# A change to a kernel

A Trainium2 kernel in Tile. Each change is traced through the code before it is run; then its result is given, and at the end why.

## The inputs

From the reference program:

~~~python
D_MODEL = 1024
BATCH = 1
SEQ = 256
DEPTH = 2
N_GROUPS = 4
GROUP_WIDTH = D_MODEL // N_GROUPS
D_MIX = N_GROUPS * GROUP_WIDTH
HEAD_DIM = 64
CHUNK = 64
EPS = 1e-6
MASK_VALUE = -1e30
MIN_POS = 1e-30
HA = GROUP_WIDTH // HEAD_DIM
DK_A = HEAD_DIM
DV_A = HEAD_DIM
HB = GROUP_WIDTH // HEAD_DIM
DK_B = HEAD_DIM // 2
DV_B = HEAD_DIM
GLA_GATE_RANK = 16
GLA_GATE_NORMALIZER = 16.0
HC = GROUP_WIDTH // HEAD_DIM
MLA_Q_RANK = 256
MLA_KV_RANK = 128
MLA_NOPE = 64
MLA_ROPE = 32
MLA_V = HEAD_DIM
ROPE_THETA = 10000.0
Q_BLOCK = 128
HD = GROUP_WIDTH // HEAD_DIM
DK_D = HEAD_DIM
DV_D = HEAD_DIM
GDN_CONV = 4
D_FF = 2816
FFN_CONV = 3
IN_SPLITS = (
    HA * DK_A, HA * DK_A, HA * DV_A, HA * DV_A,
    HB * DK_B, HB * DK_B, HB * DV_B, GLA_GATE_RANK, HB * DV_B,
    MLA_Q_RANK, MLA_KV_RANK, MLA_ROPE,
    HD * DK_D, HD * DK_D, HD * DV_D, HD, HD, HD * DV_D,
)
D_IN = sum(IN_SPLITS)
N_HEADS_A = 4
N_HEADS_B = 4
N_HEADS_C = 4
N_HEADS_D = 4
N_KV_D = 2
IDX_HEADS = 8
def setup_inputs(seed=0):
    out = dict(first_inputs(seed))
    for name, value in second_inputs(seed + 1).items():
        if name != "x":
            out[name + "_2"] = value
    return out
def setup_inputs(seed=0):
    import zlib
    import numpy as np
    out = dict(_drawn_inputs(seed))
    spreads = {}
    factors = {'lambda_k1_2': 4.733,
     'lambda_q2_2': 3.273,
     'lambda_k2_2': 3.541,
     'diff_subln_2': 46.564,
     'sinks_2': 32.013,
     'norm_post_mix_2': 4.28,
     'norm_pre_mlp_2': 4.3,
     'norm_post_mlp_2': 14.652,
     'b_forget_2': 26.36}
    for name, (base, spread) in spreads.items():
        noise = np.random.default_rng([zlib.crc32(name.encode()), seed]).standard_normal(out[name].shape)
        drawn = base * np.exp(spread * noise) if base else spread * noise
        out[name] = jnp.asarray(drawn.astype(out[name].dtype))
    for name, factor in factors.items():
        out[name] = (out[name] * factor).astype(out[name].dtype)
    return out
~~~

## The kernel

This version passes the check below. Parts that the changes do not touch are left out, as marked.

~~~python
import math
from contextlib import ExitStack
import numpy as np
import concourse.bass as bass
import concourse.tile as tile
from concourse import mybir
from concourse._compat import with_exitstack
F = mybir.dt.float32
FR = mybir.dt.float32r
BF = mybir.dt.bfloat16
I32 = mybir.dt.int32
U8 = mybir.dt.uint8
AF = mybir.ActivationFunctionType
OP = mybir.AluOpType
AX = mybir.AxisListType
PSUM = bass.MemoryType.PSUM
D = 1024
S = 256
FF1 = 2816
FF2 = 4096
EPS = 1e-6
NEG = -1e30
ORDER1 = (6, 7, 4, 5, 0, 1, 2, 3)
ORDER2 = (0, 1, 4, 5, 2, 3, 6, 7)
LEVELS = (32, 16, 8, 4, 2, 1)
WMAX = 1088
LOOK = 2
RAW = 3
SPLIT = {"mix": ("asv", ""), "ffn": ("asv", "")}
NPOOL = 2
TAIL = 3
MIXW = (3256, 3404)
def host_constants():
    P = np.arange(128)
    i, j = P[:, None], P[None, :]
    c = {}
    c["ident"] = np.eye(128)
    c["upper"] = np.concatenate([(i <= j), np.ones((128, 128))], 1)
    c["after"] = (i > j)
    m1 = -1.0 * np.concatenate([(i // 2 == j // 2) & (i > j), (i // 2 == j // 2) & (i < j)], 1)
    ms = []
    for s in (2, 4, 8, 16, 32, 64):
        ms.append((i // (2 * s) == j // (2 * s)) & (i // s % 2 == 1) & (j // s % 2 == 0))
    c["causal"] = np.where(j <= i, 0.0, NEG)
    scan = np.ones((128, 256))
    scan[:, ::64] = 0.0
    c["scan"] = scan
    inv1 = (10000.0 ** (-np.arange(0, 32, 2, dtype=np.float64) / 32)).astype(np.float32)
    ang = (np.arange(S, dtype=np.float32)[:, None] * inv1[None]).astype(np.float32).astype(np.float64)
    ang = ang.reshape(2, 128, 16).transpose(1, 0, 2)
    c["cos1"] = np.concatenate([np.cos(ang), np.cos(ang)], 2).reshape(128, 64)
    c["sin1"] = np.concatenate([-np.sin(ang), np.sin(ang)], 2).reshape(128, 64)
    off, n = {}, 0
    for k, v in c.items():
        off[k] = (n, v.shape[1])
        n += v.shape[1]
    f32 = np.concatenate([np.asarray(v, np.float32) for v in c.values()], 1)
    lm = []
    for s in LEVELS:
        jj = np.arange(64)
        lm.append(P[:, None] // s == 2 * (jj // s)[None])
    cm = np.concatenate([np.eye(128), np.where(j <= i, 0.0, NEG), np.where(j > i, 0.0, NEG), m1] + ms, 1)
    cm = np.concatenate(lm + [cm], 1)
    inv = np.concatenate([10000.0 ** (-np.arange(32) / 32.0), 10000.0 ** (-np.arange(16) / 16.0)])
    return np.ascontiguousarray(f32), np.ascontiguousarray(cm, np.float32), np.ascontiguousarray(inv[None], np.float32), off
CF, CM, CI, COFF = host_constants()
SLOTS = {"d": (("d0", 256, 4), ("d1", 1024, 9), ("d2", 2048, 14)),
         "c": (("c0", 256, 3), ("c1", 1024, 12), ("c2", 2048, 12)),
         "a": (("a0", 256, 2), ("a1", 1024, 7), ("a2", 2048, 10)),
         "b": (("c0", 256, 3), ("c1", 1024, 12), ("c2", 2048, 12)),
         "G": (("g2", 2048, 6),)}
SLOTS["m"] = SLOTS["d"]
SLOTS["e"] = (("c0", 256, 3), ("c1", 1024, 12), ("g2", 2048, 6))
GROUP2 = {"dsa": ("d", "d"), "diff": ("c", "c"), "forg": ("a", "a"), "slid": ("e", "e2")}
SLOTS["e2"] = SLOTS["e"]
PLAN2 = ("dsa", "diff", "forg", "slid")
RUN2 = (0, 1, 0, 2, 3, 0, 1, 2, 3)
STAG = {"d": "d", "m": "d", "c": "c", "b": "c", "a": "a", "e": "e", "e2": "e"}
BANKS = {"m": ("pd", "pa"), "d": ("pd", "pd"), "c": ("pc", "pc"), "a": ("pa", "pa"), "b": ("pa", "pa"), "e": ("pa", "pa"), "e2": ("acc", "acc")}
ACCS = ("acc", "acc", "pa", "pa")
NBANK = {"acc": 2, "pd": 2, "pc": 2, "pa": 2}
def _view(shape):
    names = " ".join("abcd"[:len(shape) - 1])
    return f"p ({names}) -> p {names}"
class K:
    def __init__(self, ctx, tc, a):
        self.tc, self.nc, self.a = tc, tc.nc, a
        e = ctx.enter_context
        self.cst = e(tc.tile_pool(name="cst", bufs=1))
        self.wp = e(tc.tile_pool(name="wp", bufs=1))
        self.xp = e(tc.tile_pool(name="xp", bufs=1))
        self.zp = e(tc.tile_pool(name="zp", bufs=1))
        self.sm = e(tc.tile_pool(name="sm", bufs=4))
        self.ps = e(tc.tile_pool(name="ps", bufs=1, space=PSUM))
        self.units, self.made, self.nexti, self.emitted = [], {}, 0, 0
        self.g, self.turn, self.na, self.npool = "m", False, 0, ()
        nc = self.nc
        cf = self.cst.tile([128, CF.shape[1]], F, name="cf")
        nc.sync.dma_start(cf, a["cf"])
        self.cf = cf
        self.cu = self.cst.tile([128, 64 * len(LEVELS)], U8, name="cu")
        self.cb = self.cst.tile([128, CM.shape[1] - 64 * len(LEVELS)], BF, name="cb")
        self.ident = self.c("ident")
        self.identb = self.cb[:, 0:128]
        self.hpi = self.cst.tile([128, 1], F, name="hpi")
        nc.vector.memset(self.hpi, math.pi / 2)
        self.mhalf = self.cst.tile([128, 8], F, name="mhalf")
        nc.vector.memset(self.mhalf, -0.5)
    def masks(self):
        nc = self.nc
        n = 64 * len(LEVELS)
        for dst, o, w in ((self.cb, n, 704), (self.cb, n + 704, 704), (self.cu, 0, n)):
            t = self.wp.tile([128, WMAX], F, name="raw", bufs=RAW)[:, :w]
            nc.sync.dma_start(t, self.a["cm"][:, o:o + w])
            o = o - n if dst is self.cb else o
            nc.vector.tensor_copy(dst[:, o:o + w], t)
    def c(self, name):
        o, n = COFF[name]
        return self.cf[:, o:o + n]
    def acc(self):
        self.na += 1
        return self.bank(ACCS[self.na % len(ACCS)])
    def bank(self, tag):
        return self.ps.tile([128, 512], F, name=tag, tag=tag, bufs=NBANK[tag])
    def pt(self):
        self.turn = not self.turn
        return self.bank(BANKS[self.g][self.turn])
    def acc4(self):
        return [[self.bank("acc"), self.bank("acc")], [self.bank("pc"), self.bank("pc")]]
    def z(self, shape, name, g=None, dt=F, bufs=None):
        e = 2 if dt == BF else 4
        n = math.prod(shape[1:])
        for tag, size, cnt in SLOTS[g or self.g]:
            if n * e <= size:
                t = self.zp.tile([128, size // e], dt, name=name, tag=tag, bufs=cnt)
                return t[:shape[0], :n].rearrange(_view(shape), **dict(zip("abcd", shape[1:])))
        raise AssertionError(name)
    def s(self, n, name, bufs=None, dt=F):
        return self.sm.tile([128, 8], dt, name=name, tag="s" + STAG[self.g], bufs=24)[:, :n]
    def bc_load(self, ap, n, name, g=None):
        t = self.z([128, n], name, g)
        self.nc.sync.dma_start(t, bass.AP(tensor=ap.tensor, offset=ap.offset, ap=[[0, 128], [1, n]]))
        return t
    def col_load(self, ap, rows, name):
        nc = self.nc
        r = self.z([128, 128], "colraw")
        nc.sync.dma_start(r[:rows], bass.AP(tensor=ap.tensor, offset=ap.offset, ap=[[128, rows], [1, 128]]))
        p = self.pt()
        nc.tensor.transpose(p[:, :rows], r[:rows], self.ident[:rows, :rows])
        t = self.z([128, rows], name)
        nc.scalar.activation(t, p[:, :rows], AF.Copy)
        return t
    def rsq(self, ssq, n, mul, add, name="rs"):
        g = self.nc.gpsimd
        m = self.s(n, "rq_m")
        if isinstance(mul, (list, tuple)):
            w = n // len(mul)
            for i, (mu, ad) in enumerate(zip(mul, add)):
                g.tensor_scalar(m[:, i * w:(i + 1) * w], ssq[:, i * w:(i + 1) * w], mu, ad, op0=OP.mult, op1=OP.add)
        else:
            g.tensor_scalar(m, ssq, mul, add, op0=OP.mult, op1=OP.add)
        return self.pow(m, n, name)
    def pow(self, m, n, name="rs"):
        y = self.s(n, name)
        self.nc.gpsimd.tensor_tensor(y, m, self.mhalf[:, :n], OP.pow)
        return y
    def plan(self, key, ap, rows, nk, c0, n):
        for u in range(rows // (128 * nk)):
            self.units.append((key + (u,), ap, u * 128 * nk, nk, c0, n))
    def emit(self, i):
        key, ap, r0, nk, c0, n = self.units[i]
        nc = self.nc
        ld = ap.shape[-1]
        raw = self.wp.tile([128, WMAX], F, name="raw", bufs=RAW)
        h = self.wp.tile([128, WMAX], FR, name="wh", bufs=LOOK + 1)
        l = self.wp.tile([128, WMAX], FR, name="wl", bufs=LOOK + 1)
        src = bass.AP(tensor=ap.tensor, offset=ap.offset + r0 * ld + c0, ap=[[ld, 128], [128 * ld, nk], [1, n]])
        tot = nk * n
        raw, h, l = raw[:, :tot], h[:, :tot], l[:, :tot]
        nc.sync.dma_start(raw.rearrange("p (k n) -> p k n", n=n), src)
        c, s = SPLIT["mix" if ap.shape[-1] in MIXW else "ffn"]
        if "asv"[i % 3] in c:
            nc.scalar.activation(h, raw, AF.Copy)
        else:
            nc.vector.tensor_copy(h, raw)
        e = nc.gpsimd if "asv"[i % 3] in s or i in self.npool else nc.vector
        e.tensor_tensor(l, raw, h.bitcast(F), OP.subtract)
        self.made[i] = (h.rearrange("p (k n) -> p k n", n=n), l.rearrange("p (k n) -> p k n", n=n))
    def unit(self, key):
        i = self.nexti
        assert self.units[i][0] == key, (self.units[i][0], key)
        for j in range(i, min(i + LOOK + 1, len(self.units))):
            if j >= self.emitted:
                self.emit(j)
                self.emitted = j + 1
        self.nexti += 1
        return self.made.pop(i)
    def mm3(self, out, a, b, first, last):
        (ah, al), (bh, bl) = a, b
        t = self.nc.tensor
        t.matmul(out, ah, bh, start=first, stop=False, skip_group_check=True)
        t.matmul(out, ah, bl, start=False, stop=False, skip_group_check=True)
        t.matmul(out, al, bh, start=False, stop=last, skip_group_check=True)
    def tm(self, xT, *blocks):
        xh, xl = xT
        outs = [self.acc(), self.acc()]
        c = 0
        for key, nk, n in blocks:
            for u in range(8 // nk):
                h, l = self.unit(key + (u,))
                for t in range(2):
                    ts = slice(t * 128, t * 128 + 128)
# ... lines 213 to 217 left out
        return outs
    def fm(self, xT, key, out=None):
        xh, xl = xT
        out = (self.acc() if out is None else out).rearrange("p (f t) -> p f t", f=2)
        for u in range(2):
            h, l = self.unit(key + (u,))
            for f in range(2):
                c = slice(f * 128, f * 128 + 128)
                for k in range(4):
                    kk = 4 * u + k
                    self.mm3(out[:, f], (h[:, k, c], l[:, k, c]), (xh[:, kk], xl[:, kk]), kk == 0 and f == 0, kk == 7)
        return out
    def fm_early(self, xT, key):
        nc = self.nc
        xh, xl = xT
        ps = [self.bank("pd")[:, :256], self.bank("pa")[:, :256]]
        for u in range(2):
            h, l = self.unit(key + (u,))
            for t in range(2):
                ts = slice(t * 128, t * 128 + 128)
# ... lines 238 to 247 left out
    def tsplit(self, src, t, hT, lT, k0, nk):
        nc = self.nc
        for g in range(0, nk, 4):
            n = min(4, nk - g)
            p = self.pt().rearrange("p (k i) -> p k i", k=4)
            for k in range(n):
                nc.tensor.transpose(p[:, k], src[:, (g + k) * 128:(g + k + 1) * 128], self.ident)
            o = (slice(None), slice(k0 + g, k0 + g + n), slice(t * 128, t * 128 + 128))
            nc.scalar.activation(hT[o], p[:, :n], AF.Copy)
            nc.vector.tensor_tensor(lT[o], p[:, :n], hT.bitcast(F)[o], OP.subtract)
    def new_xT(self, name="xT", n=8, bufs=1):
        return (self.xp.tile([128, n, 256], FR, name=name + "h", bufs=bufs),
                self.xp.tile([128, n, 256], FR, name=name + "l", bufs=bufs))
# ... lines 261 to 274 left out
    def halves(self, t):
        return [self.x[t][:, 512 * i:512 * i + 512] for i in range(2)]
    def pre_norm(self, gain, t, xT):
        nc = self.nc
        xs = self.halves(t)
        r = self.sum_sq(*xs)
        for hf in range(2):
            xn = self.z([128, 512], "nxn")
            nc.vector.scalar_tensor_tensor(xn, xs[hf], r, gain[hf], op0=OP.mult, op1=OP.mult)
            self.tsplit(xn, t, xT[0], xT[1], 4 * hf, 4)
    def post_norm(self, accs, gain, t):
        nc = self.nc
        r = self.sum_sq(*accs[t], True)
        ys = []
        for hf in range(2):
            y = self.z([128, 512], "ny")
            nc.vector.tensor_tensor(y, accs[t][hf], gain[hf], OP.mult)
            ys.append(y)
        for y, x in zip(ys, self.halves(t)):
            nc.vector.scalar_tensor_tensor(x, y, r, x, op0=OP.mult, op1=OP.add)
    def norms(self, accs, post, pre):
        xT = None if pre is None else self.new_xT()
        for t in range(2):
            self.g = "da"[t]
            if accs is not None:
                self.post_norm(accs, post, t)
            if pre is not None:
                self.pre_norm(pre, t, xT)
        self.g = "m"
        return xT
    def big_out(self, xT, key, order=range(8)):
        accs = self.acc4()
        steps = [(xT[0][:, kk], xT[1][:, kk], key + (kk, 0)) for kk in order]
        self.down(accs, steps, True, True)
        return accs
    def down(self, accs, steps, first, last):
        n = len(steps)
        tail = min(n, TAIL) if last else 0
# ... lines 313 to 318 left out
        units = [self.unit(s[2]) for s in steps[n - tail:]]
# ... lines 320 to 322 left out
    def down_step(self, accs, t, x, unit, first, last):
        xh, xl = x[:2]
        h, l = unit
        ts = slice(t * 128, t * 128 + 128)
        for hf in range(2):
            q = slice(hf * 512, hf * 512 + 512)
            self.mm3(accs[t][hf], (xh[:, ts], xl[:, ts]), (h[:, 0, q], l[:, 0, q]), first, last)
    @staticmethod
    def weave(*gens):
        gens = list(gens)
        while gens:
            for g in list(gens):
                try:
                    next(g)
                except StopIteration:
                    gens.remove(g)
    @staticmethod
    def phases(gens, order):
        for n, i in enumerate(order):
            if i in order[n + 1:]:
                next(gens[i])
            else:
                for _ in gens[i]:
                    pass
    def mix_out(self, m, t, y):
        self.tsplit(y, t, self.mT[0], self.mT[1], 2 * m, 2)
    def head_norm(self, src, gate, m, t, mul=1.0 / 64, add=EPS):
        nc = self.nc
        sq = self.z([128, 4, 64], "hn_sq")
        nc.scalar.activation(sq, src, AF.Square)
        ssq = self.s(4, "hn_ssq")
        nc.vector.tensor_reduce(ssq, sq, AX.X, OP.add)
        r = self.rsq(ssq, 4, mul, add)
        y = self.z([128, 4, 64], "hn_y")
        nc.vector.tensor_tensor(y, src, r[:, :, None].to_broadcast([128, 4, 64]), OP.mult)
        o = self.z([128, 256], "hn_o")
        nc.vector.tensor_tensor(o, y.rearrange("p a b -> p (a b)"), gate, OP.mult)
        self.mix_out(m, t, o)
    def softmax_av(self, t, scores, v, scale, sinkrow=None, raw=False):
        nc = self.nc
        nk = 128 * (t + 1)
        sums = self.s(4, "sm_sum")
        P = []
# ... lines 366 to 395 left out
    def av(self, t, P, v):
        nc = self.nc
        PT = []
# ... lines 399 to 414 left out
    def causal_mm(self, bv, t, start=True):
        cm = self.cb[:, 128:256]
        self.nc.tensor.matmul(bv[:, :, t * 128:t * 128 + 128], self.identb,
                              cm[:, None, :].to_broadcast([128, 2, 128]), start=start, stop=False,
                              skip_group_check=True)
    def one_head(self, q, dk):
        nc = self.nc
        out = []
        for j in range(2):
            y = self.z([128, 2, 256], "gl_q")
            nc.gpsimd.memset(y, 0.0)
            for c in range(2):
                h = 2 * j + c
                r = slice(h * dk % 128, h * dk % 128 + dk)
                nc.gpsimd.tensor_copy(y[r, c], q[r, h * dk // 128])
            out.append(y)
        return out
    def gla(self, nft, b, qm, k, v, finish, g):
# ... lines 433 to 435 left out
        A = [self.z([128, 4, 128], "gl_a") for _ in range(2)]
# ... lines 437 to 445 left out
        for lv, s in enumerate((128, 64) + LEVELS):
            E = self.z([128, nft, 256], "gl_e", g)
# ... lines 448 to 466 left out
            R = self.z([128, 2, 2, 128], "gl_r", g)
# ... lines 468 to 476 left out
            if s == 128:
# ... lines 478 to 480 left out
                X = self.z([128, 4, 128], "gl_x")
                nc.scalar.activation(X, p.rearrange("p j h i -> p (j h) i"), AF.Copy)
                continue
            M = 64 if s == 64 else 128
# ... lines 485 to 500 left out
        for t in range(2):
# ... lines 502 to 507 left out
            yield
    def mixer_a(self, l, xT):
        nc, a = self.nc, self.a
        self.g = "a"
        pq = self.fm(xT, ("aq", l))
        pf = self.fm(xT, ("af", l))
        sh = [128, 2, 256]
        sg = self.z(sh, "a_t")
        nc.scalar.activation(sg, pq, AF.Tanh, scale=0.5)
        q = self.z(sh, "a_q")
        nc.vector.scalar_tensor_tensor(q, sg, 1.0, pq, op0=OP.add, op1=OP.mult)
        e = self.z(sh, "a_t")
        nc.scalar.activation(e, pf, AF.Abs)
        nc.scalar.activation(e, e, AF.Exp, scale=-1.0)
        nc.scalar.activation(e, e, AF.Ln, bias=1.0)
        f = self.z(sh, "a_t")
        nc.vector.scalar_tensor_tensor(f, pf, 0.0, e, op0=OP.min, op1=OP.subtract)
        k = self.z(sh, "a_k")
        nc.vector.tensor_tensor(k, f, pf, OP.subtract)
        nc.scalar.activation(k, k, AF.Exp)
        if l:
            nc.scalar.activation(f, f, AF.Exp)
            for ft in range(2):
                lb, om = self.lb[:, ft:ft + 1], self.omlb[:, ft:ft + 1]
                nc.vector.tensor_scalar(f[:, ft], f[:, ft], om, lb, op0=OP.mult, op1=OP.add)
                nc.vector.tensor_scalar(k[:, ft], k[:, ft], om, None, op0=OP.mult)
            lo, hi = 2.0 ** -60, 2.0 ** 60
            nc.vector.tensor_scalar(f, f, 1e-30, None, op0=OP.max)
            f2 = self.z(sh, "a_t")
            nc.vector.tensor_scalar(f2, f, hi, 1.0, op0=OP.mult, op1=OP.min)
            nc.vector.tensor_scalar(f, f, lo, None, op0=OP.max)
            nc.scalar.activation(f, f, AF.Ln)
            nc.scalar.activation(f2, f2, AF.Ln)
            nc.vector.tensor_tensor(f, f, f2, OP.add)
        else:
            nc.vector.tensor_scalar(f, f, math.log(1e-30), None, op0=OP.max)
        b = self.z(sh, "a_b")
        for ft in range(2):
            nc.vector.tensor_tensor_scan(b[:, ft], self.c("scan"), f[:, ft], 0.0, OP.mult, OP.add)
        ps = self.tm(xT, (("ag", l), 2, 512))
        v = []
        g = []
        ng = self.half_gain(a["hgrn_norm_g"][l])
        for t in range(2):
            vt = self.z([128, 256], "a_v")
            nc.scalar.activation(vt, ps[t][:, :256], AF.Copy)
            v.append(vt)
            gs = self.z([128, 256], "a_g")
            nc.scalar.activation(gs, ps[t][:, 256:512], AF.Tanh, scale=0.5)
            gv = gs.rearrange("p (h d) -> p h d", h=4)
            nc.vector.scalar_tensor_tensor(gv, gv, 1.0, ng[:, None, :].to_broadcast([128, 4, 64]), op0=OP.add, op1=OP.mult)
            g.append(gs)
        qm = self.one_head(q, 64)
        yield
        self.g = "a"
        self.weave(self.gla(2, b, qm, k, lambda t: v[t], lambda t, o: self.head_norm(o, g[t], 0, t, add=256 * EPS), "G"))
    def mixer_b(self, l, xT):
        nc, a = self.nc, self.a
        self.g = "b"
        p = self.fm(xT, ("bqk", l))
        q = self.z([128, 1, 256], "b_q")
        k = self.z([128, 1, 256], "b_k")
        nc.scalar.activation(q[:, 0], p[:, 0], AF.Copy, scale=32 ** -0.5)
        nc.scalar.activation(k[:, 0], p[:, 1], AF.Copy)
        pv = [self.acc(), self.acc()]
        pc = self.pt()
        xh, xl = xT
        for u in range(2):
            h, lo = self.unit(("bc", l, u))
            for j in range(4):
                self.mm3(pc[:16, :256], (h[:, j, 256:272], lo[:, j, 256:272]), (xh[:, 4 * u + j], xl[:, 4 * u + j]),
                         u + j == 0, u + j == 4)
            for t in range(2):
                ts = slice(t * 128, t * 128 + 128)
                for j in range(4):
                    kk = 4 * u + j
                    self.mm3(pv[t][:, :256], (xh[:, kk, ts], xl[:, kk, ts]), (h[:, j, :256], lo[:, j, :256]), kk == 0, kk == 7)
        for u in range(2):
            h, lo = self.unit(("bg", l, u))
            for t in range(2):
                ts = slice(t * 128, t * 128 + 128)
                for j in range(4):
                    kk = 4 * u + j
                    self.mm3(pv[t][:, 256:512], (xh[:, kk, ts], xl[:, kk, ts]), (h[:, j], lo[:, j]), kk == 0, kk == 7)
        code = self.z([16, 256], "b_code")
        nc.scalar.activation(code, pc[:16, :256], AF.Copy)
        wg = self.z([16, 128], "b_wg")
        nc.sync.dma_start(wg, a["gla_w_gk2"][l])
        bg = self.col_load(a["gla_b_gk"][l], 1, "b_bg")
        pg = self.pt()[:, :256]
        nc.tensor.matmul(pg, wg, code, start=True, stop=True)
        x = self.z([128, 256], "b_x")
        nc.vector.tensor_scalar(x, pg, bg, None, op0=OP.add)
        e = self.z([128, 256], "b_e")
        nc.scalar.activation(e, x, AF.Abs)
        nc.scalar.activation(e, e, AF.Exp, scale=-1.0)
        nc.scalar.activation(e, e, AF.Ln, bias=1.0)
        nc.vector.tensor_scalar(x, x, 0.0, 1.0 / 16, op0=OP.min, op1=OP.mult)
        nc.vector.scalar_tensor_tensor(x, e, -1.0 / 16, x, op0=OP.mult, op1=OP.add)
        b = self.z([128, 1, 256], "b_b")
        nc.vector.tensor_tensor_scan(b[:, 0], self.c("scan"), x, 0.0, OP.mult, OP.add)
        v, g = [], []
        ng = self.half_gain(a["gla_norm_g"][l])
        for t in range(2):
            vt = self.z([128, 256], "a_v")
            nc.scalar.activation(vt, pv[t][:, :256], AF.Copy)
            v.append(vt)
            g.append(self.silu_gate(pv[t][:, 256:512], ng))
        qm = self.one_head(q, 32)
        yield
        self.g = "d"
        self.weave(self.gla(1, b, qm, k, lambda t: v[t], lambda t, o: self.head_norm(o, g[t], 1, t), "d"))
    def half_gain(self, ap):
        r = self.bc_load(ap, 64, "ngain")
        t = self.z([128, 64], "ngain")
        self.nc.gpsimd.tensor_scalar(t, r, 0.5, None, op0=OP.mult)
        return t
    def silu_gate(self, src, ng):
        nc = self.nc
        gs = self.z([128, 256], "a_g")
        nc.scalar.activation(gs, src, AF.Tanh, scale=0.5)
        nc.vector.scalar_tensor_tensor(gs, gs, 1.0, src, op0=OP.add, op1=OP.mult)
        gv = gs.rearrange("p (h d) -> p h d", h=4)
        nc.gpsimd.tensor_tensor(gv, gv, ng[:, None, :].to_broadcast([128, 4, 64]), OP.mult)
        return gs
    def mixer_c(self, l, xT):
        nc, a = self.nc, self.a
        self.g = "c"
# ... lines 636 to 649 left out
        def prep(t):
# ... lines 651 to 698 left out
            yield
        self.weave(prep(0), prep(1))
        yield
        self.g = "c"
# ... lines 703 to 707 left out
        def attend(t):
            def scores(bv, heads):
                self.causal_mm(bv, t)
                for i, h in enumerate(heads):
                    nc.tensor.matmul(bv[:, i], qT[t][:, h], kT[h // 2][:, h % 2, :128 * (t + 1)], start=False,
                                     stop=i == 1, skip_group_check=True)
            o, rs = yield from self.softmax_av(t, scores, lambda h, kt: V[kt][:, h], 96 ** -0.5)
            self.attn_out(o, rs, 2, t)
        self.weave(attend(0), attend(1))
    def attn_out(self, o, rs, m, t):
        y = self.z([128, 256], "hn_o")
        self.nc.vector.tensor_tensor(y.rearrange("p (h d) -> p h d", h=4), o,
                                     rs[:, :, None].to_broadcast([128, 4, 64]), OP.mult)
        self.mix_out(m, t, y)
    def rope(self, out, x, cos, sin, H, half):
        nc = self.nc
        w = 2 * half
        t1 = self.z([128, H * w], "rp1").rearrange("p (h d) -> p h d", h=H)
        t2 = self.z([128, H * w], "rp2").rearrange("p (h d) -> p h d", h=H)
        bcst = lambda c, a0, a1: c[:, None, a0:a1].to_broadcast([128, H, a1 - a0])
        nc.vector.tensor_tensor(t1, x, bcst(cos, 0, w), OP.mult)
        nc.vector.tensor_tensor(t2[:, :, :half], x[:, :, half:], bcst(sin, 0, half), OP.mult)
        nc.vector.tensor_tensor(t2[:, :, half:], x[:, :, :half], bcst(sin, half, w), OP.mult)
        nc.gpsimd.tensor_tensor(out, t1, t2, OP.add)
    def mixer_d(self, l, xT):
# ... lines 733 to 736 left out
        for g, key in enumerate(("dq", "dk", "dv")):
# ... lines 738 to 754 left out
        U, SL = self.c("upper")[:, :128], self.c("after")
        bc4 = lambda x, n: x[:, :, None].to_broadcast([128, 4, n])
        st = [{}, {}]
        def prep(t):
# ... lines 759 to 786 left out
            L = self.z([128, 4, 128], "d_L")
# ... lines 788 to 837 left out
            MT = self.z([128, 4, 128], "d_MT")
            AT = self.z([128, 4, 128], "d_AT")
            o["AT"], o["MT"] = AT, MT
            for par in range(2):
# ... lines 842 to 847 left out
                nc.gpsimd.affine_select(out=MT[:, par::2], in_=MT[:, par::2], pattern=[[0, 2], [1, 128]],
                                        compare_op=OP.is_gt, fill=0.0, base=0, channel_multiplier=-1)
        self.weave(prep(0), prep(1))
        yield
        self.g = "d"
        T, V = [None] * 2, [None] * 2
        m1, ms = self.cb[:, 384:640], self.cb[:, 640:]
        mb = lambda m: m[:, None, :].to_broadcast([128, 4, 128])
        four = lambda: self.pt().rearrange("p (h i) -> p h i", h=4)
        for t in range(2):
            MT = st[t]["MT"]
# ... lines 859 to 867 left out
        for lv in range(6):
            X = [None] * 2
# ... lines 870 to 889 left out
        TV = V
        V = lambda t, h: TV[t][:, h]
# ... lines 892 to 898 left out
        for h in range(4):
            nc.tensor.matmul(po[:, h], st[0]["AT"][:, h], v0[:, h], start=True, stop=True)
        self.head_norm(po, st[0]["gate"], 3, 0)
        kd2 = self.z([128, 4, 2, 64], "d_kd2")
        for i in range(2):
# ... lines 904 to 923 left out
        nc.scalar.activation(v1, pu, AF.Copy)
        po = self.pt()[:, :256].rearrange("p (h d) -> p h d", h=4)
        for h in range(4):
            nc.tensor.matmul(po[:, h], st[1]["qeT"][:, 2 + h // 2], Sp[:, h], start=True, stop=False)
            nc.tensor.matmul(po[:, h], st[1]["AT"][:, h], v1[:, h], start=False, stop=True)
        self.head_norm(po, st[1]["gate"], 3, 1)
    def plan_first(self, l):
        a = self.a
        w = a["w_in"][l]
        for key, nk, c, n in (("dq", 4, 2224, 256), ("dk", 4, 2480, 256), ("dv", 4, 2736, 256), ("dz", 4, 2992, 264),
                              ("aq", 4, 0, 256), ("af", 4, 256, 256), ("ag", 2, 512, 512),
                              ("bqk", 4, 1024, 256), ("bc", 4, 1280, 272), ("bg", 4, 1552, 256),
                              ("c", 2, 1808, 416)):
            self.plan((key, l), w, D, nk, c, n)
        for kk in ORDER1:
            self.plan(("out", l, kk), a["w_out"][l, kk * 128:kk * 128 + 128], 128, 1, 0, D)
        np_ = FF1 // 256
        for p in range(np_ + 1):
            if p < np_:
                self.plan(("gate", l, p), a["ffn_w_gate"][l], D, 4, p * 256, 256)
                self.plan(("up", l, p), a["ffn_w_up"][l], D, 4, p * 256, 256)
            if p:
                self.plan(("down", l, p - 1), a["ffn_w_down"][l, (p - 1) * 256:p * 256], 256, 1, 0, D)
    def first_ffn(self, l, xT):
        nc, a = self.nc, self.a
        cw = self.col_load(a["ffn_conv_w"][l], 66, "f_cw")
        np_ = FF1 // 256
        accs = self.acc4()
        g = {}
        for p in range(np_ + 1):
            if p < np_:
                pg = self.fm(xT, ("gate", l, p), self.pt()) if p else self.fm_early(xT, ("gate", l, p))
                c = self.z([128, 2, 256], "f_c")
                for f in range(2):
                    w = lambda j: cw[:, j * 22 + 2 * p + f:j * 22 + 2 * p + f + 1]
                    nc.scalar.activation(c[:, f], pg[:, f], AF.Copy, scale=w(2))
                    for d in (1, 2):
                        nc.vector.scalar_tensor_tensor(c[:, f, d:], pg[:, f, :256 - d], w(2 - d), c[:, f, d:],
                                                       op0=OP.mult, op1=OP.add)
                nc.scalar.activation(c, c, AF.Gelu_apprx_tanh)
                pu = self.fm(xT, ("up", l, p), self.pt()) if p else self.fm_early(xT, ("up", l, p))
                y = self.z([128, 2, 256], "f_y")
                nc.vector.tensor_tensor(y, c, pu, OP.mult)
                gh = self.z([128, 2, 256], "f_h", dt=FR)
                nc.scalar.activation(gh, y, AF.Copy)
                gl = self.z([128, 2, 256], "f_l", dt=FR)
                nc.vector.tensor_tensor(gl, y, gh.bitcast(F), OP.subtract)
                g[p] = (gh, gl)
            if p and p != np_ - 1:
                self.down(accs, [(g[q][0][:, k], g[q][1][:, k], ("down", l, q, k)) for q in sorted(g) if q < p for k in range(2)],
                          p == 1, p == np_)
                g = {q: v for q, v in g.items() if q >= p}
        return accs
    def gains(self, ap):
        return [self.bc_load(ap[512 * i:512 * i + 512], 512, "gain") for i in range(2)]
    def first_layer(self, l, last):
        nc, a = self.nc, self.a
        xT = self.norms(last[0], last[1], self.gains(a["pre_mix_g"][l]))
        self.mT = self.new_xT("mT")
        self.phases((self.mixer_d(l, xT), self.mixer_a(l, xT), self.mixer_b(l, xT), self.mixer_c(l, xT)), (0, 1, 2, 3, 0, 3, 1, 2))
        self.g = "m"
        g2 = self.gains(a["post_mix_g"][l])
        accs = self.big_out(self.mT, ("out", l), ORDER1)
        xT = self.norms(accs, g2, self.gains(a["pre_ffn_g"][l]))
        g4 = self.gains(a["post_ffn_g"][l])
        return self.first_ffn(l, xT), g4
    def lower_bounds(self):
        nc = self.nc
        r = self.col_load(self.a["hgrn_lb_logits"], 4, "lbr")
# ... lines 993 to 1005 left out
        self.lb = self.cst.tile([128, 2], F, name="lb")
# ... lines 1007 to 1009 left out
        self.omlb = self.cst.tile([128, 2], F, name="omlb")
        nc.vector.tensor_scalar(self.omlb, self.lb, -1.0, 1.0, op0=OP.mult, op1=OP.add)
    def rope_tables(self):
        nc = self.nc
        pi_ = self.z([128, 2], "rt_pi", dt=I32)
        p = self.a["positions_2"]
        nc.sync.dma_start(pi_, bass.AP(tensor=p.tensor, offset=p.offset, ap=[[1, 128], [128, 2]]))
# ... lines 1017 to 1026 left out
        nc.vector.tensor_scalar(k, k2, -12582912.0, None, op0=OP.add)
        c1, c2 = 6.25, 17.0 / 512
        for c in (c1, c2, 2 * math.pi - c1 - c2):
            nc.vector.scalar_tensor_tensor(ang, k, -c, ang, op0=OP.mult, op1=OP.add)
        nc.vector.tensor_scalar(ang, ang, 3.1415925, -3.1415925, op0=OP.min, op1=OP.max)
# ... lines 1032 to 1037 left out
        for w, o, n in ((64, 0, 32), (32, 32, 16)):
            ct = self.cst.tile([128, 2, w], F, name=f"rc{w}")
            st = self.cst.tile([128, 2, w], F, name=f"rs{w}")
# ... lines 1041 to 1044 left out
    def plan_second(self, l):
        a = self.a
        w = a["w_in_2"][l]
        blocks = {"dsa": (("2vi", 2, 512, 512), ("2iw", 2, 1024, 328), ("2qk", 2, 0, 512)),
                  "diff": (("2c", 2, 2124, 512), ("2cv", 4, 2636, 256)),
                  "forg": (("2bq", 4, 1352, 256), ("2bk", 4, 1608, 256), ("2bv", 4, 1864, 260)),
                  "slid": (("2d", 2, 2892, 512),)}
        for mixer in PLAN2:
            for key, nk, c, n in blocks[mixer]:
                self.plan((key, l), w, D, nk, c, n)
        for kk in ORDER2:
            self.plan(("2out", l, kk), a["w_out_2"][l, kk * 128:kk * 128 + 128], 128, 1, 0, D)
        np_ = FF2 // 256
        for p in range(np_ + 1):
            if p < np_:
                self.plan(("2up", l, p), a["w_mlp_up_2"][l], D, 4, p * 256, 256)
            if p:
                self.plan(("2down", l, p - 1), a["w_mlp_down_2"][l, (p - 1) * 256:p * 256], 256, 1, 0, D)
        self.plan(("2pp", l), a["w_ple_proj_2"][l], 256, 1, 0, D)
        for kk in range(8):
            self.plan(("2pg", l, kk), a["w_ple_gate_2"][l, kk * 128:kk * 128 + 128], 128, 1, 0, D)
    def padded(self, w, name):
        out = [self.z([128, 2, 256], name) for _ in range(128 // w)]
        for y in out:
            self.nc.gpsimd.memset(y, 0.0)
        return out
    def pad_copy(self, dst, src, w, ts=slice(None)):
        for c, y in enumerate(dst):
            r = slice(c * w, c * w + w)
            self.nc.scalar.activation(y[r, :, ts], src[r], AF.Copy)
    def heads_T(self, src, n, dst, t):
# ... lines 1076 to 1079 left out
        for g in range(0, n, 2):
# ... lines 1081 to 1083 left out
            if isinstance(y, list):
                self.pad_copy(y, p[:, g:g + m], 128 // len(y), ts)
            else:
                nc.scalar.activation(y[:, :m, ts], p[:, g:g + m], AF.Copy)
    def rope_heads(self, src, H, w, t, name):
        y = self.z([128, H * w], name)
        c, s = self.rt[w]
        self.rope(y.rearrange("p (h d) -> p h d", h=H), src.rearrange("p (h d) -> p h d", h=H), c[:, t], s[:, t], H, w // 2)
        return y
    def dsa(self, l, xT):
        nc = self.nc
        self.g = GROUP2["dsa"][0]
        qT, kT = qkT = [self.padded(64, "2_qz"), self.z([128, 2, 256], "2_qkT")]
        iT = [self.padded(64, "2_iz"), self.padded(64, "2_iz"), self.z([128, 2, 256], "2_iT")]
# ... lines 1098 to 1119 left out
        def choose(t):
# ... lines 1121 to 1123 left out
            for h0 in range(0, 8, per):
# ... lines 1125 to 1131 left out
                for i, h in enumerate(hl):
                    if h0 + i == 0:
                        nc.vector.tensor_scalar(sc, rl[:, i], iw[t][:, h:h + 1], None, op0=OP.mult)
                    else:
                        nc.vector.scalar_tensor_tensor(sc, rl[:, i], iw[t][:, h:h + 1], sc, op0=OP.mult, op1=OP.add)
                yield
            d = sc[:, t * 128:t * 128 + 128]
            nc.vector.tensor_tensor(d, d, self.c("causal"), OP.add)
            for i in range(8):
# ... lines 1141 to 1143 left out
                yield
            sb = self.z([128, 256], "2_sb", dt=BF)[:, :nk]
            nc.vector.tensor_scalar(sb, sc, -2e38, NEG, op0=OP.is_gt, op1=OP.mult)
            sbs[t] = sb
        yield
        self.g = GROUP2["dsa"][1]
        self.weave(choose(0), choose(1))
        def attend(t):
            nk = 128 * (t + 1)
            sb = sbs[t]
            def scores(bv, heads):
                nc.tensor.matmul(bv, self.identb, sb[:, None, :].to_broadcast([128, 2, nk]), start=True, stop=False,
                                 skip_group_check=True)
                self.causal_mm(bv, t, start=False)
                for i, h in enumerate(heads):
                    nc.tensor.matmul(bv[:, i], qT[h % 2][:, h // 2, t * 128:t * 128 + 128], kT[:, h // 2, :nk],
                                     start=False, stop=i == 1, skip_group_check=True)
            o, rs = yield from self.softmax_av(t, scores, lambda h, kt: V[kt][:, h * 64:h * 64 + 64], 64 ** -0.5)
            self.attn_out(o, rs, 0, t)
# ... lines 1163 to 1194 left out
            def scores(bv, heads):
                self.causal_mm(bv, t)
                for i, h in enumerate(heads):
                    f = [x[:, h:h + 1].to_broadcast([128, 128]) for x in lf]
                    nc.tensor.matmul(bv[:, i], f[0], U1[:, :nk], start=False, stop=False, skip_group_check=True)
                    if t:
                        nc.tensor.matmul(bv[:, i, 128:], f[1], U1[:, :128], start=False, stop=False, skip_group_check=True)
                    nc.tensor.matmul(bv[:, i], qT[h % 2][:, h // 2, t * 128:t * 128 + 128], kT[:, h // 2, :nk],
                                     start=False, stop=i == 1, skip_group_check=True)
# ... lines 1204 to 1206 left out
    def differential(self, l, xT):
# ... lines 1208 to 1227 left out
        V = []
# ... lines 1229 to 1237 left out
                def scores(bv, heads):
                    self.causal_mm(bv, t)
                    for i, h in enumerate(heads):
                        hm = 2 * h + m
                        nc.tensor.matmul(bv[:, i], qT[hm % 4][:, hm // 4, t * 128:t * 128 + 128], kT[:, hm // 4, :nk],
                                         start=False, stop=i == 1, skip_group_check=True)
# ... lines 1244 to 1256 left out
    def sliding(self, l, xT):
# ... lines 1258 to 1262 left out
        V = []
# ... lines 1264 to 1280 left out
            def scores(bv, heads):
                self.causal_mm(bv, t)
                if t:
                    nc.tensor.matmul(bv[:, :, :128], self.identb, wm[:, None, :].to_broadcast([128, 2, 128]),
                                     start=False, stop=False, skip_group_check=True)
                for i, h in enumerate(heads):
                    nc.tensor.matmul(bv[:, i], qT[h % 2][:, h // 2, t * 128:t * 128 + 128], kT[:, h // 2, :nk],
                                     start=False, stop=i == 1, skip_group_check=True)
# ... lines 1289 to 1294 left out
    def second_layer(self, l, last):
        nc, a = self.nc, self.a
        xT = self.norms(last[0], last[1], self.gains(a["norm_pre_mix_2"][l]))
        self.mT = self.new_xT("mT")
        mixers = {"dsa": self.dsa, "diff": self.differential, "forg": self.forgetting, "slid": self.sliding}
        self.phases([mixers[m](l, xT) for m in PLAN2], RUN2)
        self.g = "m"
        g2 = self.gains(a["norm_post_mix_2"][l])
        accs = self.big_out(self.mT, ("2out", l), ORDER2)
        xT = self.norms(accs, g2, self.gains(a["norm_pre_mlp_2"][l]))
# ... lines 1305 to 1313 left out
        for p in range(np_ + 1):
            if p < np_:
                pu = self.fm(xT, ("2up", l, p), self.pt()) if p > 1 else self.fm_early(xT, ("2up", l, p))
                r = self.z([128, 2, 256], "f_c")
                nc.scalar.activation(r, pu, AF.Relu)
                y = self.z([128, 2, 256], "f_y")
                nc.scalar.activation(y, r, AF.Square)
                gh = self.z([128, 2, 256], "f_h", dt=FR)
                nc.scalar.activation(gh, y, AF.Copy)
                gl = self.z([128, 2, 256], "f_l", dt=FR)
                nc.vector.tensor_tensor(gl, y, gh.bitcast(F), OP.subtract)
                g[p] = (gh, gl)
# ... lines 1326 to 1339 left out
        xT = self.new_xT("mT")
# ... lines 1341 to 1355 left out
    def run(self, out, layers=(("f", 0), ("f", 1), ("s", 0), ("s", 1))):
        nc = self.nc
        self.x = []
        for t in range(2):
            xt = self.xp.tile([128, D], F, name=f"x{t}")
# ... lines 1361 to 1363 left out
        for b, l in layers:
            (self.plan_first if b == "f" else self.plan_second)(l)
        self.lower_bounds()
        self.rope_tables()
        last = None, None
        for b, l in layers:
            last = (self.first_layer if b == "f" else self.second_layer)(l, last)
        if last[0] is not None:
            self.norms(*last, None)
        for t in range(2):
            nc.sync.dma_start(out[0, t * 128:t * 128 + 128], self.x[t])
@with_exitstack
def tile_hybrid(ctx: ExitStack, tc: tile.TileContext, ins, out, **kw):
    K(ctx, tc, ins).run(out, **kw)
_INS = ['x', 'w_in', 'w_out', 'pre_mix_g', 'post_mix_g', 'pre_ffn_g', 'post_ffn_g', 'hgrn_lb_logits', 'hgrn_norm_g',
# ... lines 1379 to 1383 left out
def kernel(**inputs):
    import concourse.bacc as _bacc
    from concourse.bass_utils import run_bass_kernel_spmd as _run
    nc = _bacc.Bacc("TRN2", target_bir_lowering=False, num_devices=1)
    arrays, aps = {}, {}
    for name in _INS:
        a = np.ascontiguousarray(inputs[name])
        arrays[f"in_{name}_dram"] = a
        aps[name] = nc.dram_tensor(f"in_{name}_dram", a.shape, mybir.dt.from_np(a.dtype), kind="ExternalInput").ap()
    for name, a in (("cf", CF), ("cm", CM), ("ci", CI)):
        arrays[f"in_{name}_dram"] = a
        aps[name] = nc.dram_tensor(f"in_{name}_dram", a.shape, mybir.dt.from_np(a.dtype), kind="ExternalInput").ap()
    out = nc.dram_tensor("out_0_dram", (1, S, D), F, kind="ExternalOutput").ap()
    with tile.TileContext(nc) as tc:
        tile_hybrid(tc, aps, out)
    r = _run(nc, [arrays], core_ids=[0])
    return r.results[0]["out_0_dram"]
~~~

## The check

Each version is built for the chip and then run in the instruction-level simulator with its race detector on. The run must end, and the outputs must be finite and agree with the reference within bounds. A version can fail by a data race, a semaphore race, a deadlock, NaN or inf, wrong values, a read of memory that it has not written, or a refusal by the build. The simulator fills memory that was never written with NaN and refuses most reads of bytes that still belong to an earlier tile. Tile gives a tile its slot at its first write; tiles of one tag take their slots in the order in which the code first writes them, while other ready work may be reordered; a deadlock over slots is found when the kernel is built.

## Change 1, to the kernel above

~~~diff
--- before.py
+++ after.py
@@ -26,6 +26,7 @@
 WMAX = 1088
 LOOK = 2
 RAW = 3
+WB = 3
 SPLIT = {"mix": ("asv", ""), "ffn": ("asv", "")}
 NPOOL = 2
 TAIL = 3
@@ -64,13 +65,13 @@
     inv = np.concatenate([10000.0 ** (-np.arange(32) / 32.0), 10000.0 ** (-np.arange(16) / 16.0)])
     return np.ascontiguousarray(f32), np.ascontiguousarray(cm, np.float32), np.ascontiguousarray(inv[None], np.float32), off
 CF, CM, CI, COFF = host_constants()
-SLOTS = {"d": (("d0", 256, 4), ("d1", 1024, 9), ("d2", 2048, 14)),
-         "c": (("c0", 256, 3), ("c1", 1024, 12), ("c2", 2048, 12)),
-         "a": (("a0", 256, 2), ("a1", 1024, 7), ("a2", 2048, 10)),
-         "b": (("c0", 256, 3), ("c1", 1024, 12), ("c2", 2048, 12)),
+SLOTS = {"d": (("d0", 256, 4), ("d1", 1024, 8), ("d2", 2048, 10)),
+         "c": (("c0", 256, 3), ("c1", 1024, 11), ("c2", 2048, 9)),
+         "a": (("a0", 256, 2), ("a1", 1024, 7), ("a2", 2048, 7)),
+         "b": (("c0", 256, 3), ("c1", 1024, 11), ("c2", 2048, 9)),
          "G": (("g2", 2048, 6),)}
 SLOTS["m"] = SLOTS["d"]
-SLOTS["e"] = (("c0", 256, 3), ("c1", 1024, 12), ("g2", 2048, 6))
+SLOTS["e"] = (("c0", 256, 3), ("c1", 1024, 11), ("g2", 2048, 6))
 GROUP2 = {"dsa": ("d", "d"), "diff": ("c", "c"), "forg": ("a", "a"), "slid": ("e", "e2")}
 SLOTS["e2"] = SLOTS["e"]
 PLAN2 = ("dsa", "diff", "forg", "slid")
@@ -93,6 +94,7 @@
         self.sm = e(tc.tile_pool(name="sm", bufs=4))
         self.ps = e(tc.tile_pool(name="ps", bufs=1, space=PSUM))
         self.units, self.made, self.nexti, self.emitted = [], {}, 0, 0
+        self.tails = set()
         self.g, self.turn, self.na, self.npool = "m", False, 0, ()
         nc = self.nc
         cf = self.cst.tile([128, CF.shape[1]], F, name="cf")
@@ -167,13 +169,17 @@
     def plan(self, key, ap, rows, nk, c0, n):
         for u in range(rows // (128 * nk)):
             self.units.append((key + (u,), ap, u * 128 * nk, nk, c0, n))
+    def tail(self):
+        n = len(self.units)
+        self.tails.update(range(n - TAIL, n))
     def emit(self, i):
         key, ap, r0, nk, c0, n = self.units[i]
         nc = self.nc
         ld = ap.shape[-1]
         raw = self.wp.tile([128, WMAX], F, name="raw", bufs=RAW)
-        h = self.wp.tile([128, WMAX], FR, name="wh", bufs=LOOK + 1)
-        l = self.wp.tile([128, WMAX], FR, name="wl", bufs=LOOK + 1)
+        tag, bufs, w = ("t", TAIL, D) if i in self.tails else ("w", WB, WMAX)
+        h = self.wp.tile([128, w], FR, name="wh", tag=tag + "h", bufs=bufs)
+        l = self.wp.tile([128, w], FR, name="wl", tag=tag + "l", bufs=bufs)
         src = bass.AP(tensor=ap.tensor, offset=ap.offset + r0 * ld + c0, ap=[[ld, 128], [128 * ld, nk], [1, n]])
         tot = nk * n
         raw, h, l = raw[:, :tot], h[:, :tot], l[:, :tot]
@@ -937,6 +943,7 @@
             self.plan((key, l), w, D, nk, c, n)
         for kk in ORDER1:
             self.plan(("out", l, kk), a["w_out"][l, kk * 128:kk * 128 + 128], 128, 1, 0, D)
+        self.tail()
         np_ = FF1 // 256
         for p in range(np_ + 1):
             if p < np_:
@@ -944,6 +951,7 @@
                 self.plan(("up", l, p), a["ffn_w_up"][l], D, 4, p * 256, 256)
             if p:
                 self.plan(("down", l, p - 1), a["ffn_w_down"][l, (p - 1) * 256:p * 256], 256, 1, 0, D)
+        self.tail()
     def first_ffn(self, l, xT):
         nc, a = self.nc, self.a
         cw = self.col_load(a["ffn_conv_w"][l], 66, "f_cw")
@@ -1054,15 +1062,18 @@
                 self.plan((key, l), w, D, nk, c, n)
         for kk in ORDER2:
             self.plan(("2out", l, kk), a["w_out_2"][l, kk * 128:kk * 128 + 128], 128, 1, 0, D)
+        self.tail()
         np_ = FF2 // 256
         for p in range(np_ + 1):
             if p < np_:
                 self.plan(("2up", l, p), a["w_mlp_up_2"][l], D, 4, p * 256, 256)
             if p:
                 self.plan(("2down", l, p - 1), a["w_mlp_down_2"][l, (p - 1) * 256:p * 256], 256, 1, 0, D)
+        self.tail()
         self.plan(("2pp", l), a["w_ple_proj_2"][l], 256, 1, 0, D)
         for kk in range(8):
             self.plan(("2pg", l, kk), a["w_ple_gate_2"][l, kk * 128:kk * 128 + 128], 128, 1, 0, D)
+        self.tail()
     def padded(self, w, name):
         out = [self.z([128, 2, 256], name) for _ in range(128 // w)]
         for y in out:
@@ -1394,7 +1405,7 @@
         arrays[f"in_{name}_dram"] = a
         aps[name] = nc.dram_tensor(f"in_{name}_dram", a.shape, mybir.dt.from_np(a.dtype), kind="ExternalInput").ap()
     out = nc.dram_tensor("out_0_dram", (1, S, D), F, kind="ExternalOutput").ap()
-    with tile.TileContext(nc) as tc:
+    with tile.TileContext(nc, schedule_with_timeline_sim=True) as tc:
         tile_hybrid(tc, aps, out)
     r = _run(nc, [arrays], core_ids=[0])
     return r.results[0]["out_0_dram"]
~~~

### Trace

1. The hunks, in order.
 - `WB = 3` is a new constant.
 - `SLOTS`: d1 9→8, d2 14→10, c1 12→11 (in c, b and e), c2 12→9, a2 10→7. d0, c0, a0, a1 and g2 stay.
 - `self.tails = set()` holds unit indices.
 - `tail()` adds the last `TAIL` = 3 unit indices. `emit` picks tags `th`/`tl` (3 buffers, 1024 wide) for those units and `wh`/`wl` (3 buffers, 1088 wide) for the rest. `raw` is unchanged.
 - `plan_first` calls `tail()` after `out` and after `down`. `plan_second` calls it after `2out`, `2down` and `2pg`.
 - `TileContext(nc, schedule_with_timeline_sim=True)` alters the order chosen by the scheduler.
 - No engine instruction, PSUM bank, shape of a z tile or explicit semaphore changes.

2. Which units get the tail tags? The `out` units number eight with one unit each, so the last three are the last three of ORDER1 (1, 2, 3). For `down`, np_ = 11. At p = 10 the plan appends gate 10, up 10 and down 9 (two units); at p = 11 it appends down 10 (two units). The last three are (9,1), (10,0), (10,1). In `first_ffn` p = 10 is skipped by `p != np_ - 1`, and p = 11 calls `down` with q = 9 and 10, four steps, of which the last three are held together. The sets agree. For `2down`, np_ = 16 gives (14,1), (15,0), (15,1); its caller is left out in part. `2pg` has eight units, so the last three are kk = 5, 6, 7.

3. Does a tail unit exceed 1024 columns? `tot = nk * n` is 1 × 1024 for each of these plans. `h[:, :tot]` fits exactly. The subtraction still reads the same `raw` and `h`, and `self.made[i]` carries the handle whatever its tag. This closes.

4. Does lookahead over the two tag families form a cycle? At the first tail unit i, `unit` emits up to i+2, all three in `t` slots. The second and third tail units emit i+3 and i+4, which are ordinary units in `w` slots. Those wait only for readers of earlier ordinary units, already traced. The previous tail group has been read long before. This is looser than the earlier sharing, and it closes.

5. Space. In bytes per partition:
 - wp: raw 13056, wh 13056, wl 13056, th 12288, tl 12288, together 63744.
 - zp: d 1024+8192+20480 = 29696; c 768+11264+18432 = 30464; a 512+7168+14336 = 22016; g2 12288; together 94464.
 - xp: xT 16384, mT 16384, x0 and x1 8192, together 40960.
 - cst: cf 4096, cu 384, cb 2816, rope tables 1536, and four small tiles padded to 32 each, 128, together 8960.
 - sm: four tags × 24 × 32 = 3072.
 The sum is 211200. The Trainium skill's SBUF page gives about 208 KiB usable. About 1,600 remain. Growth is 24576 − 22528 = 2048. The visible tiles fit; an unseen constant tile could matter, but none is shown.

6. Is a2 = 7 enough in `mixer_a`? First writes run sg, q, e, f, k, f2, b: seven tiles, and sg is dead after q. The two `gl_q` tiles reuse sg and e or f. In `gla`, k, b, two `gl_q` and two `gl_a` make six, and `gl_x` makes seven. It is exactly full on the printed lines. The a1 count is a_v 2, a_g 2, hn_sq, hn_y, hn_o = 7 of 7, as before. It closes on the printed lines only.

7. Is d2 = 10 enough in `first_ffn`? Two `gain` tiles of g4, f_h and f_l for two values of p (four), plus f_c and f_y, make eight. It closes. In `norms`, four gains, two `ny` and one `nxn` make seven, plus whatever sum_sq takes. It fits unless that unseen part takes more than three.

8. Is d2 = 10 enough in `dsa`? `padded(64, ...)` gives two tiles of [128, 2, 256], 2048 bytes, and each is written at once by `memset`. So qT takes two slots and the two `2_iz` lists take four: six held. `2_qkT` and `2_iT` take one slot each at their first write: eight. All are read after the preparation, qT and kT in `attend`. The iT reads are in left-out lines of `choose`; the index scores there need them.

9. What is written beside those eight? The unit ("2qk", l) is 512 columns wide, and the destination list `qkT` takes four 128-column blocks, q and k together. `rope_heads` makes `y = self.z([128, H * w], name)`. With H = 8 and w = 64 this is 512 floats, 2048 bytes, tag d2. `rope` makes `rp1` and `rp2` of the same size, and `nc.gpsimd.tensor_tensor(out, t1, t2, OP.add)` needs all three at once.
 - At t = 0: iT 5 (the plan puts 2vi and 2iw first), qT 2, then t1, t2, y. That is 10 of 10. `2_qkT` then takes a slot freed by t1 or t2.
 - At t = 1: held are 5 + 2 + 1 = 8. t1 and t2 take the last two. y finds none, and t1 and t2 cannot be released before the add that writes y.
 That demand is 11. The former 14 covered it.

10. Can anything release one of the eight first? qT and kT wait for `attend`, which needs t = 1. The `choose` tiles of tag d2 come later in code order, so they cannot be written ahead of y. The calls themselves (1098 to 1119) are left out. H = 8 in one call is inferred from the 512-wide unit and the four-block destination, not seen. If q and k were rotated apart, the tiles would be 1024 bytes under d1 and the cycle would not form.

11. Other tight places. In `mixer_d` the stored AT and MT for two t are four d2 tiles, `qeT`, indexed up to 3 in blocks of 128 columns, probably adds two, and the level loop keeps T, V and X for two t. That sits at or near 10. Its lines are left out, so no finding follows. In c2, `gl_q` 2 and mixer_c's qT and kT (about four) leave three of nine for the woven softmax; softmax_av is left out.

12. Does the scheduler flag alter data? Dependencies are still tracked by Tile; the flag changes ordering. It does not supply a slot, since tiles of one tag keep their order of first write.

13. Weighing. The tail tags, indices and widths hold, and the visible space sum fits with about 1,600 bytes left. The risk is the cut of d2 from 14 to 10 against eight long-lived tiles plus the three-tile rope at t = 1, with mixer_d near the same limit. The forecast is a slot deadlock found by the build, tempered by the unseen calls in dsa.

Verdict before the run: it deadlocks (chance of passing: 40 in 100).

### Result

The version deadlocked.

~~~text
DeadlockException: Deadlock detected!
Tile 2_r_9048 (needed by I-9054, InstTensorTensor from kernel.py::737) is waiting for a slot of tag 'd2' of pool 'zp' (bufs=10); all of that tag's slots are held by 2_iT_8748, 2_iz_8740, 2_iz_8741, 2_iz_8744, 2_iz_8745, 2_qkT_8739, 2_qz_8735, 2_qz_8736, rp1_9049, rp2_9050.
Tile wh_10263 (needed by I-10266, InstActivation from kernel.py::189) is waiting for a slot of tag 'wh' (without tag= or offset=, a tile's tag is its name) of pool 'wp' (bufs=3); all of that tag's slots are held by wh_10245, wh_9632, wh_9650.
Tile raw_10346 (needed by I-10349, InstDMACopy from kernel.py::186) is waiting for a slot of tag 'raw' (without tag= or offset=, a tile's tag is its name) of pool 'wp' (bufs=3); all of that tag's slots are held by raw_10262, raw_10280, raw_10340.
If the tiles on a line above must be live at the same time, raise bufs= for their tag or give some of them another tag.
  line 1408, in kernel: with tile.TileContext(nc, schedule_with_timeline_sim=True) as tc:
~~~

## Trying a fix

Step 9 already found this: eight held tiles (2_qz, 2_iz, 2_iT, 2_qkT) plus rp1_9049 and rp2_9050 fill the ten d2 slots, and 2_r_9048 is the eleventh. The wh and raw waits likely follow from it. Forming the cosine product in y itself removes rp1 without enlarging zp.

~~~diff
--- before.py
+++ after.py
@@ -726,8 +726,9 @@
                                      rs[:, :, None].to_broadcast([128, 4, 64]), OP.mult)
         self.mix_out(m, t, y)
-    def rope(self, out, x, cos, sin, H, half):
+    def rope(self, out, x, cos, sin, H, half, t1=None):
         nc = self.nc
         w = 2 * half
-        t1 = self.z([128, H * w], "rp1").rearrange("p (h d) -> p h d", h=H)
+        if t1 is None:
+            t1 = self.z([128, H * w], "rp1").rearrange("p (h d) -> p h d", h=H)
         t2 = self.z([128, H * w], "rp2").rearrange("p (h d) -> p h d", h=H)
         bcst = lambda c, a0, a1: c[:, None, a0:a1].to_broadcast([128, H, a1 - a0])
@@ -1100,5 +1101,6 @@
         y = self.z([128, H * w], name)
         c, s = self.rt[w]
-        self.rope(y.rearrange("p (h d) -> p h d", h=H), src.rearrange("p (h d) -> p h d", h=H), c[:, t], s[:, t], H, w // 2)
+        yv = y.rearrange("p (h d) -> p h d", h=H)
+        self.rope(yv, src.rearrange("p (h d) -> p h d", h=H), c[:, t], s[:, t], H, w // 2, yv)
         return y
     def dsa(self, l, xT):
~~~

At t = 1 the eight held tiles plus y and rp2 make ten, exactly the d2 count, and the final add works elementwise in place. The pool sizes stay as they were, so no space is added. Other callers of rope_heads also need one tile less, and direct callers of rope are unchanged. A later shortage in choose, the softmax, the second MLP or the cut c2 and d1 tags may still show, since their lines are partly left out. Chance of passing: 60 in 100.

The patched version passed the check.

The pass confirms that ten d2 slots suffice once `rope_heads` passes `yv` as `t1`; the patched version was not run on a chip. The patch cures the fault for the check and gives up no part of the change, only the separate `rp1` tile in those calls. "Other callers of rope_heads" rests on left-out lines. Direct callers of `rope` still take both temporaries; raising d2 instead would cost 2048 bytes against step 5's margin of about 1,600.

## Why change 1 failed

The deciding rule is that a tile gets its slot at its first write, stated in the check and borne out by the message: the add needs a slot for its output while it still holds both inputs, and those are released only after it. Before the change the 14 d2 slots left three beyond the demand of eleven.

On a chip. The build stops while the instructions are being ordered, so no program exists and nothing reaches a chip.

On a chip. The build stops while the instructions are being ordered, so no program exists and nothing reaches a chip.

The trace in hindsight. The forecast was right, and step 9 decided it. The byte sum of step 5 recounts to 211200, with growth of 2048. The result settles the doubt of step 10: the rope temporaries and the result all carry tag d2, so the call was wider than 256 floats and q and k were not rotated apart; 512 floats stays inferred from the unit and the destination list. That it is the t = 1 call stays likely, from `2_qkT` being held already. Step 11 rested on left-out lines. For mixer_d the result settles it: its d2 tiles come before those of `dsa` in code order, so they had all been given slots when the build stalled, and ten were enough there. The patched version keeps d2 at 10, c2 at 9 and a2 at 7 and passes, so the softmax that step 11 worried about did not deadlock at those counts.

To carry over. When a tag's slot count is cut, count, at each first write of a tile of that tag, the tiles of the tag that cannot yet be released, and add the one being written. The inputs of the writing instruction count if they carry that tag. In a loop the peak often comes in a later iteration, when all the long-lived tiles are already written.
